# A change to a kernel

A Trainium2 kernel in Tile for eight cores. Each change is traced through the code before it is run; then its result is given, and at the end why.

## The inputs

From the reference program:

~~~python
D_MODEL = 1024
BATCH = 1
SEQ = 1024
DEPTH = 1
FFN_HIDDEN = 2816
H_A = 4
DK_A = 128
DV_A = 256
CONV_W = 4
CHUNK = 64
H_B = 8
DH_B = 128
SB_BLOCK = 128
PLE_DIM = 256
LN_EPS = 1e-5
DEEPNORM_ALPHA = (2 * DEPTH) ** 0.25
DEEPNORM_BETA = (8 * DEPTH) ** -0.25
A_QK_W = 2 * H_A * DK_A
A_V_W = H_A * DV_A
A_O_W = H_A * DV_A
B_QKV_W = 3 * H_B * DH_B
GATE_W = 2 * D_MODEL
SPLIT_IDX = list(np.cumsum([A_QK_W, A_V_W, A_O_W, H_A, H_A, B_QKV_W]))
N_IN = A_QK_W + A_V_W + A_O_W + 2 * H_A + B_QKV_W + GATE_W
kernel_name = "hybrid_mlstm_stickbreaking_macaron_deepnorm"
_drawn_inputs = setup_float32
def setup_float32(seed: int = 0) -> dict:
    key = jax.random.key(0)
    ks = jax.random.split(key, 20)
    f32 = jnp.float32
    def dense(k, shape, fan_in, scale=1.0):
        return jax.random.normal(k, shape, f32) * (scale * fan_in ** -0.5)
    x = jax.random.normal(ks[0], (BATCH, SEQ, D_MODEL), f32)
    p = jax.random.normal(ks[1], (DEPTH, BATCH, SEQ, PLE_DIM), f32)
    ln_g = 1.0 + 0.02 * jax.random.normal(ks[2], (DEPTH, 4, D_MODEL), f32)
    ln_b = 0.02 * jax.random.normal(ks[3], (DEPTH, 4, D_MODEL), f32)
    ffn_wg = dense(ks[4], (DEPTH, 2, D_MODEL, FFN_HIDDEN), D_MODEL)
    ffn_wu = dense(ks[5], (DEPTH, 2, D_MODEL, FFN_HIDDEN), D_MODEL)
    ffn_wd = dense(ks[6], (DEPTH, 2, FFN_HIDDEN, D_MODEL), FFN_HIDDEN, DEEPNORM_BETA)
    w_in = dense(ks[7], (DEPTH, D_MODEL, N_IN), D_MODEL)
    b_in = 0.01 * jax.random.normal(ks[8], (DEPTH, N_IN), f32)
    b_forget = jnp.linspace(3.0, 6.0, H_A, dtype=f32)[None, :] + 0.1 * jax.random.normal(ks[9], (DEPTH, H_A), f32)
    conv_w = dense(ks[10], (DEPTH, CONV_W, A_QK_W), CONV_W)
    conv_b = 0.01 * jax.random.normal(ks[11], (DEPTH, A_QK_W), f32)
    mh_norm_g = 1.0 + 0.02 * jax.random.normal(ks[12], (DEPTH, H_A, DV_A), f32)
    w_branch_a = dense(ks[13], (DEPTH, A_V_W, D_MODEL), A_V_W)
    w_branch_b = dense(ks[14], (DEPTH, H_B * DH_B, D_MODEL), H_B * DH_B)
    w_mix_out = dense(ks[15], (DEPTH, D_MODEL, D_MODEL), D_MODEL, DEEPNORM_BETA)
    w_ple = dense(ks[16], (DEPTH, PLE_DIM, D_MODEL), PLE_DIM, DEEPNORM_BETA)
    w_ple_gate = dense(ks[17], (DEPTH, D_MODEL, D_MODEL), D_MODEL)
    b_ple_gate = 0.01 * jax.random.normal(ks[18], (DEPTH, D_MODEL), f32)
    return {"x": x, "p": p, "ln_g": ln_g, "ln_b": ln_b, "ffn_wg": ffn_wg, "ffn_wu": ffn_wu,
            "ffn_wd": ffn_wd, "w_in": w_in, "b_in": b_in, "b_forget": b_forget, "conv_w": conv_w,
            "conv_b": conv_b, "mh_norm_g": mh_norm_g, "w_branch_a": w_branch_a,
            "w_branch_b": w_branch_b, "w_mix_out": w_mix_out, "w_ple": w_ple,
            "w_ple_gate": w_ple_gate, "b_ple_gate": b_ple_gate}
def setup_float32(seed=0):
    import zlib
    import numpy as np
    out = dict(_drawn_inputs(seed))
    spreads = {}
    factors = {'b_in': 6.098, 'conv_b': 8.0, 'mh_norm_g': 31.255, 'b_ple_gate': 57.248}
    for name, (base, spread) in spreads.items():
        noise = np.random.default_rng([zlib.crc32(name.encode()), seed]).standard_normal(out[name].shape)
        drawn = base * np.exp(spread * noise) if base else spread * noise
        out[name] = __import__('jax').numpy.asarray(drawn.astype(out[name].dtype))
    for name, factor in factors.items():
        out[name] = (out[name] * factor).astype(out[name].dtype)
    return out
def setup_inputs():
    return {k: jnp.asarray(v).astype(jnp.bfloat16) for k, v in setup_float32(0).items()}
~~~

## The kernel

This version passes the check below. Lines that stand in the diff are not repeated here, as marked.

~~~python
import concourse.bass as bass
import concourse.tile as tile
from concourse import mybir
from concourse.libnrt import PhysicalAddress, get_dma_mask_from_physical, logical_to_physical_core_id
from concourse.kernels.custom_comms.operand import DstId, remote_transfer
AF = mybir.ActivationFunctionType
OP = mybir.AluOpType
ET = mybir.EngineType
BF = mybir.dt.bfloat16
F32 = mybir.dt.float32
ALPHA = 2.0 ** 0.25
EPS = 1e-5
HID = 2816
NEG = -1e30
TOK = ("core_a", "core_b", "hbm")
GROUPS = [list(range(8))]
WSLOTS = 12
def input_shard_spec():
    return {"x": (None, ("core_a", "core_b"), None), "p": (None, None, TOK, None)}
class K:
    def __init__(self, tc, ins, outs):
        self.tc, self.nc, self.ins, self.out = tc, tc.nc, ins, outs[0]
        self.hold = None
    def psum(self):
        return self.pp.tile([128, 512], F32, name="mm", tag="mm")
    def acc(self):
        return self.pp.tile([128, 512], F32, name="acc", tag="acc", bufs=2)
    def psumT(self):
        return self.pp.tile([128, 1024], BF, name="pt", tag="mm")
    def b2(self, name, shape, dt=BF):
        return self.sp.tile(shape, dt, name=name, tag="b2", bufs=15)
    def f4(self, name, shape, dt=F32):
        return self.sp.tile(shape, dt, name=name, tag="f4", bufs=4)
    def wslot(self):
        return self.wp.tile([128, 4096], BF, name="w", tag="w")
    def load(self, dst, src):
        i = self.nc.sync.dma_start(out=dst, in_=src)
        if self.hold is not None:
            self.tc.add_manual_dep(i.ins, self.hold.ins.name, mybir.DependencyInfo(
                mybir.DependencyClass.Sync, mybir.DependencyReason.DATA), reason="after the exchange")
        return i
    def load_w(self, src, k, n):
        v = self.wslot()[:, : k * n].rearrange("p (k n) -> p k n", k=k)
        self.load(v, src.rearrange("(k p) n -> p k n", p=128))
        return v
    def ffn_load(self, i, t0, nt):
        ins = self.ins
        wg = ins["ffn_wg"][0, i].rearrange("(k p) n -> p k n", p=128)
        wu = ins["ffn_wu"][0, i].rearrange("(k p) n -> p k n", p=128)
        wd = ins["ffn_wd"][0, i].rearrange("(k p) n -> p k n", p=128)
        gu, down = [], []
        for c in range(0, nt, 2):
            m = min(2, nt - c)
            t = self.wslot()
            g = t[:, 0:m * 1024].rearrange("p (k n) -> p k n", k=8)
            u = t[:, 2048:2048 + m * 1024].rearrange("p (k n) -> p k n", k=8)
            self.load(g, wg[:, :, bass.ds((t0 + c) * 128, m * 128)])
            self.load(u, wu[:, :, bass.ds((t0 + c) * 128, m * 128)])
            gu.append((c, m, g, u))
        for c in range(0, nt, 4):
            m = min(4, nt - c)
            d = self.wslot()[:, 0:m * 1024].rearrange("p (k n) -> p k n", k=m)
            self.load(d, wd[:, bass.ds(t0 + c, m), :])
            down += [d[:, j, :] for j in range(m)]
        return gu, down
    def ffn_up(self, gu, nt, xT, N):
        nc = self.nc
        hT = self.sp.tile([128, nt, N], BF, name="hT", tag="hT", bufs=1)
        for c, m, g, u in gu:
            pg, pu = self.psum(), self.psum()
            for ps, w in ((pg, g), (pu, u)):
                for h in range(m):
                    for k in range(8):
                        nc.tensor.matmul(ps[:, h * N:(h + 1) * N], w[:, k, h * 128:(h + 1) * 128], xT[:, k, :],
                                         start=(k == 0), stop=(k == 7))
            sg = self.sp.tile([128, 512], BF, name="sg", tag="sg", bufs=2)
            nc.scalar.activation(sg[:, :m * N], pg[:, :m * N], AF.Silu)
            nc.vector.tensor_mul(hT[:, c:c + m, :].rearrange("p a b -> p (a b)"), sg[:, :m * N], pu[:, :m * N])
        return hT
    def ffn_down(self, hT, down, b, acc):
        accs = [acc(), acc()]
        for n in range(2):
            for h, w in enumerate(down):
                self.nc.tensor.matmul(accs[n][:], hT[:, h, b * 128:(b + 1) * 128], w[:, n * 512:(n + 1) * 512],
                                      start=(h == 0), stop=(h == len(down) - 1))
        return accs
    def stats(self, r, accs, res, scale):
        nc = self.nc
        st = self.sp.tile([128, 2, 6], F32, name="st", tag="st", bufs=2)
        mv = self.sp.tile([128, 2], F32, name="mv", tag="mv", bufs=2)
        rs = self.sp.tile([128, 1], F32, name="rs", tag="rs", bufs=2)
        for n in range(2):
            sl = slice(n * 512, (n + 1) * 512)
# ... lines 94 to 101 stand in the diff
        r = self.f4("r", [128, 1024])
        mv, rs = self.stats(r, [a[:] for a in accs], res, scale)
        xn = self.b2("xn", [128, 1024])
        xT = self.b2("xT", [128, 8, 128])
# ... lines 106 to 122 stand in the diff
        t = self.f4("resid", [128, 1024])
        nc.vector.scalar_tensor_tensor(t[:], xn[:], ALPHA, self.gb[:, li, :], OP.mult, OP.mult)
        nc.vector.scalar_tensor_tensor(t[:], self.gb[:, 4 + li, :], ALPHA, t[:], OP.mult, OP.add)
        return t
    def exchange(self, out, in_, pattern, repeat):
        tc = self.tc
        with tc.collective(replica_groups=GROUPS, shared_outs=[out[:]], sems=1) as cc:
            (recv,) = cc.sems
            kw = dict(repeat=pattern) if repeat else dict(rearrange=pattern)
            inc = cc.remote_dma_broadcast_einops(out[:], in_[:], remote_sem=recv, **kw)
            cc.wait_inc(recv, inc, acquire=[out[:]])
        return cc.last_trigger
    def to_pair(self, out, in_):
        tc = self.tc
        with tc.collective(replica_groups=GROUPS, shared_outs=[out], sems=2) as cc:
            recv, entered = cc.sems
            inc = cc.remote_sem_update_broadcast(entered).ins.remote_sem_inc()
            for arm in tc.SwitchCoreId([ET.Pool], n=128):
                me = arm.pa.phys
                to = logical_to_physical_core_id(arm.logical ^ 1, arm.node_id_4, trn_type="TRN2")
                pa = PhysicalAddress.from_phys(to)
                cc.remote_dma_fused([remote_transfer(dst_ids=[DstId(rid=pa.rid, pnc=pa.pnc)],
                                                     dma_engine_mask=get_dma_mask_from_physical(me, to),
                                                     remote_sem=recv.sem, src=in_, dst=out)])
            cc.wait_inc(recv, 16, acquire=[out])
            cc.wait_inc(entered, inc, acquire=[out])
    def consts(self):
        nc, cp, ins = self.nc, self.cp, self.ins
        ident = self.ident = cp.tile([128, 128], BF, name="ident")
        identf = self.identf = cp.tile([128, 128], F32, name="identf")
        ones_f = self.ones_f = cp.tile([128, 128], F32, name="ones_f")
        ones_b = self.ones_b = cp.tile([128, 128], BF, name="ones_b")
        nones = self.nones = cp.tile([128, 128], BF, name="nones")
        self.mhalf = cp.tile([128, 4], F32, name="mhalf")
        nc.vector.memset(self.mhalf[:], -0.5)
        nc.vector.memset(ones_f[:], 1.0)
        nc.vector.memset(ones_b[:], 1.0)
        nc.vector.memset(nones[:], -1.0)
        def sel(out, in_, op, fill, mult=1, pat=-1, n=128):
# ... lines 162 to 167 stand in the diff
        sel(self.ntri[:], nones[:], OP.is_ge, 0.0, mult=1, pat=-1)
        zero = cp.tile([128, 128], BF, name="zero")
        nc.vector.memset(zero[:], 0.0)
        self.mstrict = cp.tile([128, 128], BF, name="mstrict")
        sel(self.mstrict[:], zero[:], OP.is_gt, NEG, mult=-1, pat=1)
        self.mincl = cp.tile([128, 128], BF, name="mincl")
        sel(self.mincl[:], zero[:], OP.is_ge, NEG, mult=-1, pat=1)
        self.selb = cp.tile([4, 4, 128], BF, name="selb")
        nc.vector.memset(self.selb[:], 1.0)
        nc.gpsimd.affine_select(out=self.selb[:], in_=self.selb[:], pattern=[[-1, 4], [0, 128]], compare_op=OP.is_equal,
                                fill=0.0, base=0, channel_multiplier=1)
        self.selc = cp.tile([8, 8, 128], F32, name="selc")
        nc.vector.memset(self.selc[:], 1.0)
        nc.gpsimd.affine_select(out=self.selc[:], in_=self.selc[:], pattern=[[-1, 8], [0, 128]], compare_op=OP.is_equal,
# ... lines 182 to 227 stand in the diff
        self.gb = self.cp.tile([128, 8, 1024], BF, name="gb")
        for l in range(4):
            self.load(self.gb[:, l, :], self.ins["ln_g"][0, l:l + 1, :].broadcast_to([128, 1024]))
            self.load(self.gb[:, 4 + l, :], self.ins["ln_b"][0, l:l + 1, :].broadcast_to([128, 1024]))
    def gate_load(self, c0):
        w = self.ins["w_in"][0]
        return [self.load_w(w[:, c0 + h * 512:c0 + h * 512 + 512], 8, 512) for h in range(2)]
    def gatesT(self, ws, b0, name):
# ... lines 236 to 250 stand in the diff
             tc.tile_pool(name="sb", bufs=1) as self.sp, tc.tile_pool(name="ps", bufs=6, space=bass.MemoryType.PSUM) as self.pp:
            self.body()
    def body(self):
        tc, nc, ins = self.tc, self.nc, self.ins
        cp, sp = self.cp, self.sp
        pid = self.pid = nc.partition_id()
        odd = pid % 2
        x = [self.b2("x%d" % b, [128, 1024]) for b in range(2)]
        nc.sync.dma_start(out=x[1][:], in_=ins["x"][0, bass.ds(128 - odd * 128, 128), :])
        nc.sync.dma_start(out=x[0][:], in_=ins["x"][0, bass.ds(odd * 128, 128), :])
        gu, down = self.ffn_load(0, odd * 11, 11)
        self.consts()
        x0T = self.f4("x0T", [128, 8, 256], BF)
        for b in (1, 0):
            pt = self.psumT()
            for k in range(8):
                nc.tensor.transpose(pt[:, k * 128:(k + 1) * 128], x[b][:, k * 128:(k + 1) * 128], self.ident[:])
            eng = nc.vector.tensor_copy if b == 0 else nc.scalar.copy
# ... lines 269 to 278 stand in the diff
        nc.scalar.copy(snd[:, 0:512], accs[0][:])
        nc.vector.tensor_copy(snd[:, 512:1024], accs[1][:])
        self.to_pair(rcv[:], snd[:])
        nc.vector.scalar_tensor_tensor(res0[:], rcv[:], 0.5, res0[:], OP.mult, OP.add)
        accs = self.ffn_down(hT, down, 0, self.psum)
        xn, self.x1T = self.ln(accs, res0, 0.5, 0)
        X = cp.tile([128, 8, 8, 128], BF, name="X", tag="X")
        self.hold = self.exchange(X[:].rearrange("p r k t -> p r (k t)"), self.x1T[:].rearrange("p k t -> p (k t)"), "R p f -> S p R f", True)
        sgo = self.gatesT(wo, 0, "sgo")
        for k in range(8):
            nc.vector.tensor_scalar(sgo[:, k, :], sgo[:, k, :], 1.0, self.mhg[:, k:k + 1], OP.add, OP.mult)
        wga, wgb = self.gate_load(6152), self.gate_load(7176)
        self.gb_load()
        br = {n: [self.load_w(ins[n][0][:, h * 512:h * 512 + 512], 8, 512) for h in range(2)] for n in ("w_branch_a", "w_branch_b")}
        wmix = [self.load_w(ins["w_mix_out"][0][:, n * 512:(n + 1) * 512], 8, 512) for n in range(2)]
        res1 = self.residual(xn, 0)
        wqk, wv = wh
        vb = self.b2("vb", [128, 8, 128])
        va = sp.tile([128, 8, 129], BF, name="va")
        gif = sp.tile([128, 8, 8], F32, name="gif")
        nc.vector.memset(va[:, :, 128:129], 1.0)
        for j in range(8):
            ps = self.psum()
            for k in range(8):
                nc.tensor.matmul(ps[:, 0:264], X[:, j, k, :], wv[:, k, :], start=(k == 0), stop=(k == 7))
            nc.vector.tensor_add(gif[:, j, :], ps[:, 256:264], self.brow[:, 256:264])
            nc.vector.tensor_add(vb[:, j, :], ps[:, 0:128], self.brow[:, 0:128])
            nc.vector.tensor_add(va[:, j, 0:128], ps[:, 128:256], self.brow[:, 128:256])
        def projT(c, evac):
            for th in range(2):
                ps = self.psum()
# ... lines 310 to 316 stand in the diff
                u = uu[:, i, :]
                nc.vector.memset(u[:, 0:3], 0.0)
# ... lines 319 to 325 stand in the diff
                    ps = self.psum()
                    for j in range(4):
                        nc.tensor.matmul(ps[:], dg[:, j, :], u[:, th * 512 + j:th * 512 + j + 512], start=(j == 0), stop=(j == 3))
                    nc.scalar.activation(o[:, th * 512:(th + 1) * 512], ps[:], AF.Silu, bias=self.cols[:, 100 + i:101 + i])
                if sc != 1.0:
                    nc.vector.tensor_scalar(o[:], o[:], sc, None, OP.mult)
                qk.append(o)
# ... lines 333 to 350 stand in the diff
        for n in range(2):
            for k in range(8):
                nc.tensor.matmul(accs[n][:], mT[:, k, :], wmix[n][:, k, :], start=(k == 0), stop=(k == 7))
        xn, x2T = self.ln(accs, res1, 0.5, 1)
        gu, down = self.ffn_load(1, 0, 22)
        hT = self.ffn_up(gu, 22, x2T, 128)
        res2 = self.residual(xn, 1)
        accs = self.ffn_down(hT, down, 0, self.acc)
        pin = self.b2("pin", [128, 256])
        nc.sync.dma_start(out=pin[:], in_=ins["p"][0, 0])
        wple = self.load_w(ins["w_ple"][0], 2, 1024)
        wpg = [self.load_w(ins["w_ple_gate"][0][:, n * 512:(n + 1) * 512], 8, 512) for n in range(2)]
        xn, x3T = self.ln(accs, res2, 0.5, 2)
        pt = self.psumT()
        pT = self.b2("pT", [128, 2, 128])
        for k in range(2):
            nc.tensor.transpose(pt[:, k * 128:(k + 1) * 128], pin[:, k * 128:(k + 1) * 128], self.ident[:])
        nc.vector.tensor_copy(pT[:].rearrange("p a b -> p (a b)"), pt[:, 0:256])
        pple = self.f4("pple", [128, 1024])
        for n in range(2):
            ps = self.psum()
            sl = slice(n * 512, (n + 1) * 512)
            for k in range(2):
                nc.tensor.matmul(ps[:], pT[:, k, :], wple[:, k, sl], start=(k == 0), stop=(k == 1))
            nc.vector.tensor_copy(pple[:, sl], ps[:])
        res3 = self.residual(xn, 2)
        sg = self.f4("plg", [128, 1024])
        for n in range(2):
            sl = slice(n * 512, (n + 1) * 512)
            ps = self.psum()
            for k in range(8):
                nc.tensor.matmul(ps[:], x3T[:, k, :], wpg[n][:, k, :], start=(k == 0), stop=False)
            nc.tensor.matmul(ps[:], self.ones_b[0:1, :], self.bpg[:, sl], start=False, stop=True)
            nc.scalar.activation(sg[:, sl], ps[:], AF.Tanh, scale=0.5)
            nc.vector.scalar_tensor_tensor(sg[:, sl], sg[:, sl], 1.0, pple[:, sl], OP.add, OP.mult)
        r = res3
        mv, rs = self.stats(r, [sg[:, 0:512], sg[:, 512:1024]], res3, 0.5)
        nc.vector.tensor_scalar(r[:], r[:], mv[:, 0:1], rs[:], OP.subtract, OP.mult)
        nc.vector.tensor_mul(r[:], r[:], self.gb[:, 3, :])
        o = self.b2("o", [128, 1024])
        nc.vector.tensor_add(o[:], r[:], self.gb[:, 7, :])
        every = cp.tile([128, 8, 1024], BF, name="every", tag="X")
        self.exchange(every, o, "R p f -> S p R f", True)
        nc.sync.dma_start(out=self.out[0].rearrange("(r p) f -> p r f", p=128), in_=every[:])
    def head_load(self):
        src = self.ins["w_in"][0].rearrange("(k p) n -> p k n", p=128)
        h128, a128 = self.pid * 128, (self.pid // 2) * 128
        wv = self.wslot()[:, 0:8 * 264].rearrange("p (k n) -> p k n", k=8)
        for i, off in enumerate((h128 + 5128, h128 + 1024)):
            self.load(wv[:, :, i * 128:(i + 1) * 128], src[:, :, bass.ds(off, 128)])
        self.load(wv[:, :, 256:264], src[:, :, 3072:3080])
        wqk = self.wslot()[:].rearrange("p (c k n) -> p c k n", c=4, k=8)
        for i, off in ((2, a128), (3, a128 + 512), (0, h128 + 3080), (1, h128 + 4104)):
            self.load(wqk[:, i], src[:, :, bass.ds(off, 128)])
        return wqk, wv
    def t8(self, name, w=8, p=128, dt=F32):
        return self.sp.tile([p, w], dt, name=name)
    def mlstm_gates(self, gif):
        nc, sp, pid, t8 = self.nc, self.sp, self.pid, self.t8
        a = pid // 2
        gi, gf, lf = t8("gi"), t8("gf"), t8("lf")
# ... lines 412 to 417 stand in the diff
        tot, inc, F, av = t8("tot"), t8("inc"), t8("Fc"), t8("av")
        nc.vector.tensor_copy(tot[:], ps[:, 8:16])
        nc.vector.tensor_tensor_scan(inc[:], self.ones_f[:, 0:8], tot[:], 0.0, OP.mult, OP.add)
        nc.vector.tensor_sub(inc[:], inc[:], tot[:])
        nc.vector.tensor_add(F[:], ps[:, 0:8], inc[:])
        nc.vector.tensor_add(av[:], gi[:], F[:])
        ps = self.psum()
        nc.tensor.transpose(ps[0:8, 0:128], av[:], self.identf[:])
        aT, Ml, M, nM = t8("aT", 128, 8), t8("Ml", 128, 8), t8("M", 128, 8), t8("nM", 128, 8)
        nc.vector.tensor_copy(aT[:], ps[0:8, 0:128])
        nc.vector.tensor_tensor_scan(Ml[:], aT[:], aT[:], 0.0, OP.max, OP.max)
        ps = self.psum()
        nc.tensor.matmul(ps[0:1, 0:8], Ml[:, 127:128], self.identf[0:8, 0:8], start=True, stop=True)
        prow, tm = t8("prow", 9, 1), t8("tm", 8, 1)
        nc.vector.memset(prow[:, 0:1], 0.0)
        nc.vector.tensor_copy(tm[:], ps[0:1, 0:8])
        nc.vector.tensor_tensor_scan(prow[:, 1:9], tm[:], tm[:], 0.0, OP.max, OP.max)
        ps = self.psum()
        nc.tensor.matmul(ps[:, 0:9], self.ones_f[0:1, :], prow[:], start=True, stop=True)
        PB = t8("PB", 9)
        nc.vector.tensor_copy(PB[:], ps[:, 0:9])
        ps = self.psum()
        nc.tensor.matmul(ps[0:8, 0:1], prow[:, 0:8], self.ones_f[0:1, 0:1], start=True, stop=True)
        pc = t8("pc", 1, 8)
        nc.vector.tensor_copy(pc[:], ps[0:8, 0:1])
        nc.vector.tensor_scalar(M[:], Ml[:], pc[:], None, OP.max)
        nc.vector.tensor_scalar(nM[:], M[:], -1.0, None, OP.mult)
        ps = self.psum()
        nc.tensor.transpose(ps[:, 0:8], M[:], self.identf[0:8, 0:8])
        Mc, ex = t8("Mc"), t8("ex", 32)
        nc.vector.tensor_copy(Mc[:], ps[:, 0:8])
        nc.vector.tensor_sub(ex[:, 0:8], PB[:, 0:8], Mc[:])
        nc.vector.tensor_sub(ex[:, 8:16], F[:], Mc[:])
# ... lines 451 to 459 stand in the diff
        D = self.f4("D", [128, 1024])
        P = self.b2("P", [128, 1024])
        for g in range(2):
            pm, pS = self.psum(), self.psum()
            for cc in range(4):
                c, sl = 4 * g + cc, slice(cc * 128, (cc + 1) * 128)
                gs = slice(c * 128, (c + 1) * 128)
                nc.tensor.matmul(pm[:, sl], self.selc[:, c, :], nM[:], start=True, stop=False)
                nc.tensor.matmul(pm[:, sl], self.ident[:], self.mincl[:], start=False, stop=True)
                nc.tensor.matmul(pS[:, sl], kaT[:, gs], qaT[:, gs], start=True, stop=True)
            for cc in range(4):
                c, sl = 4 * g + cc, slice(cc * 128, (cc + 1) * 128)
                nc.scalar.activation(D[:, c * 128:(c + 1) * 128], pm[:, sl], AF.Exp, bias=av[:, c:c + 1])
            nc.vector.tensor_mul(P[:, g * 512:(g + 1) * 512], D[:, g * 512:(g + 1) * 512], pS[:])
        pt = self.psumT()
        for c in range(8):
# ... lines 476 to 506 stand in the diff
        ya = self.b2("ya", [128, 8, 128])
        nc.vector.tensor_mul(ya[:], num[:, :, 0:128], den[:].unsqueeze(2).broadcast_to([128, 8, 128]))
        return ya
    PIECES = [(th, i) for th in (1, 0) for i in range(4 * th + 3, -1, -1)]
    @staticmethod
    def piece(th, i):
        t0 = max(128 * i, 512 * th)
        return t0 - 512 * th, slice(t0, 512 * th + 512), 128 * i >= 512 * th
    def sb_keep(self, qT, kT):
        nc = self.nc
        S = self.cp.tile([128, 12, 512], BF, name="S", tag="X")
        for n, (th, i) in enumerate(self.PIECES):
            o, ts, diag = self.piece(th, i)
            pz = self.psum()
            nc.tensor.matmul(pz[:, o:512], kT[:, 128 * i:128 * i + 128], qT[:, ts], start=True, stop=not diag, skip_group_check=True)
            if diag:
# ... lines 523 to 529 stand in the diff
        accO = None
        for n, (th, i) in enumerate(self.PIECES):
            o, ts, diag = self.piece(th, i)
            first = 0 if th == 1 else 8
            if n == first:
                accO = self.acc()
            pr = self.psum()
# ... lines 537 to 551 stand in the diff
        st = sp.tile([128, 4, 6], F32, name="hst")
        mv = sp.tile([128, 4, 2], F32, name="hmv")
        rs = sp.tile([128, 4], F32, name="hrs")
        yn = self.b2("yn", [128, 1024])
        y = yar[:].rearrange("p (h s) d -> p h (s d)", s=2)
        for h in range(4):
            nc.vector.bn_stats(st[:, h, :], y[:, h, :])
        for h in range(4):
            nc.vector.bn_aggr(mv[:, h, :], st[:, h, :])
        nc.vector.tensor_scalar_add(rs[:], mv[:, :, 1], EPS)
        nc.gpsimd.tensor_tensor(rs[:], rs[:], self.mhalf[:], OP.pow)
        for h in range(4):
            nc.vector.tensor_scalar(yn[:, h * 256:(h + 1) * 256], y[:, h, :], mv[:, h, 0:1], rs[:, h:h + 1], OP.subtract, OP.mult)
        pt = self.psumT()
        for k in range(8):
            nc.tensor.transpose(pt[:, k * 128:(k + 1) * 128], yn[:, k * 128:(k + 1) * 128], self.ident[:])
        yaT = self.b2("yaT", [128, 8, 128])
        nc.vector.tensor_mul(yaT[:].rearrange("p a b -> p (a b)"), pt[:], sgo[:].rearrange("p a b -> p (a b)"))
        return yaT
    def merge(self, yaT, ybT, sga, sgb, br):
        nc = self.nc
        mA = self.f4("mA", [128, 8, 128])
        mT = self.b2("mT", [128, 8, 128])
        fl = lambda t, half: t[:, half * 4:half * 4 + 4, :].rearrange("p a b -> p (a b)")
        for yT, wn, sg in ((yaT, "w_branch_a", sga), (ybT, "w_branch_b", sgb)):
            for half, w in enumerate(br[wn]):
                ps = self.psum()
                for m in range(4):
                    for k in range(8):
                        nc.tensor.matmul(ps[:, m * 128:(m + 1) * 128], w[:, k, m * 128:(m + 1) * 128], yT[:, k, :],
                                         start=(k == 0), stop=(k == 7))
                if sg is sga:
                    nc.vector.scalar_tensor_tensor(fl(mA, half), fl(sg, half), 1.0, ps[:], OP.add, OP.mult)
                else:
                    t = self.b2("mtmp", [128, 512], F32)
                    nc.vector.scalar_tensor_tensor(t[:], fl(sg, half), 1.0, ps[:], OP.add, OP.mult)
                    nc.vector.tensor_add(fl(mT, half), fl(mA, half), t[:])
        return mT
def kernel(tc, ins, outs):
    K(tc, ins, outs).run()
~~~

## The check

Each version is built for the chip and then run in the instruction-level simulator with its race detector on. The run must end, and the outputs must be finite and agree with the reference within bounds. A version can fail by a data race, a semaphore race, a deadlock, NaN or inf, wrong values, a read of memory that it has not written, or a refusal by the build. The simulator fills memory that was never written with NaN and refuses most reads of bytes that still belong to an earlier tile. Tile gives a tile its slot at its first write; tiles of one tag take their slots in the order in which the code first writes them, while other ready work may be reordered; a deadlock over slots is found when the kernel is built.

## Change 1, to the kernel above

~~~diff
--- before.py
+++ after.py
@@ -94,8 +94,7 @@
             nc.vector.scalar_tensor_tensor(r[:, sl], accs[n], scale, res[:, sl], OP.mult, OP.add)
             nc.vector.bn_stats(st[:, n, :], r[:, sl])
         nc.vector.bn_aggr(mv[:], st[:])
-        nc.vector.tensor_scalar_add(mv[:, 1:2], mv[:, 1:2], EPS)
-        nc.gpsimd.tensor_tensor(rs[:], mv[:, 1:2], self.mhalf[:, 0:1], OP.pow)
+        nc.gpsimd.scalar_tensor_tensor(rs[:], mv[:, 1:2], EPS, self.mhalf[:, 0:1], OP.add, OP.pow)
         return mv, rs
     def ln(self, accs, res, scale, li):
         nc = self.nc
@@ -106,17 +105,18 @@
         for n in range(2):
             sl = slice(n * 512, (n + 1) * 512)
             nc.vector.tensor_scalar(xn[:, sl], r[:, sl], mv[:, 0:1], rs[:], OP.subtract, OP.mult)
-            pt = self.psumT()
-            for k in range(4):
-                kk = n * 4 + k
-                nc.tensor.transpose(pt[:, k * 128:(k + 1) * 128], xn[:, kk * 128:(kk + 1) * 128], self.ident[:])
-            for k in range(4):
-                kk = n * 4 + k
-                g, b = self.cols[:, 8 * li + kk:8 * li + kk + 1], self.cols[:, 32 + 8 * li + kk:33 + 8 * li + kk]
-                if k % 2:
-                    nc.scalar.activation(xT[:, kk, :], pt[:, k * 128:(k + 1) * 128], AF.Identity, bias=b, scale=g)
-                else:
-                    nc.vector.tensor_scalar(xT[:, kk, :], pt[:, k * 128:(k + 1) * 128], g, b, OP.mult, OP.add)
+            for h in range(2):
+                pt = self.psumT()
+                for k in range(2):
+                    kk = n * 4 + h * 2 + k
+                    nc.tensor.transpose(pt[:, k * 128:(k + 1) * 128], xn[:, kk * 128:(kk + 1) * 128], self.ident[:])
+                for k in range(2):
+                    kk = n * 4 + h * 2 + k
+                    g, b = self.cols[:, 8 * li + kk:8 * li + kk + 1], self.cols[:, 32 + 8 * li + kk:33 + 8 * li + kk]
+                    if h == 0:
+                        nc.scalar.activation(xT[:, kk, :], pt[:, k * 128:(k + 1) * 128], AF.Identity, bias=b, scale=g)
+                    else:
+                        nc.vector.tensor_scalar(xT[:, kk, :], pt[:, k * 128:(k + 1) * 128], g, b, OP.mult, OP.add)
         return xn, xT
     def residual(self, xn, li):
         nc = self.nc
@@ -162,6 +162,7 @@
             nc.gpsimd.affine_select(out=out, in_=in_, pattern=[[pat, n]], compare_op=op, fill=fill, base=0, channel_multiplier=mult)
         sel(ident[:], ones_b[:], OP.is_equal, 0.0)
         sel(identf[:], ones_f[:], OP.is_equal, 0.0)
+        self.small_loads()
         self.triU = cp.tile([128, 128], F32, name="triU")
         sel(self.triU[:], ones_f[:], OP.is_ge, 0.0, mult=-1, pat=1)
         self.ntri = cp.tile([128, 128], BF, name="ntri")
@@ -182,46 +183,43 @@
                                 fill=0.0, base=0, channel_multiplier=1)
     def small_loads(self):
         nc, cp, ins = self.nc, self.cp, self.ins
-        pid = self.pid
-        a128 = (pid // 2) * 128
-        h128 = pid * 128
-        rows = self.b2("rows", [128, 128])
+        a128, h128 = (self.pid // 2) * 128, self.pid * 128
+        rows = self.rows = self.b2("rows", [128, 128])
         nc.vector.memset(rows[:], 0.0)
-        dma = nc.gpsimd.dma_start
+        b_in = ins["b_in"][0]
+        dma = nc.scalar.dma_start
         def put(r0, n, src):
             dma(out=rows[r0:r0 + n, :], in_=src)
         put(0, 32, ins["ln_g"][0].rearrange("l (k c) -> (l k) c", c=128))
         put(32, 32, ins["ln_b"][0].rearrange("l (k c) -> (l k) c", c=128))
-        b_in = ins["b_in"]
         put(88, 8, ins["mh_norm_g"][0].rearrange("h (k c) -> (h k) c", c=128))
-        put(96, 1, b_in[:, bass.ds(h128 + 3080, 128)])
-        put(97, 1, b_in[:, bass.ds(h128 + 4104, 128)])
-        put(98, 1, b_in[:, bass.ds(a128, 128)])
-        put(99, 1, b_in[:, bass.ds(a128 + 512, 128)])
-        put(100, 1, ins["conv_b"][:, bass.ds(a128, 128)])
-        put(101, 1, ins["conv_b"][:, bass.ds(a128 + 512, 128)])
-        put(102, 4, ins["conv_w"][0, :, bass.ds(a128, 128)])
-        put(106, 4, ins["conv_w"][0, :, bass.ds(a128 + 512, 128)])
+        put(96, 2, b_in[3080:5128].rearrange("(r c) -> r c", r=2)[:, bass.ds(h128, 128)])
+        put(98, 2, b_in[0:1024].rearrange("(r c) -> r c", r=2)[:, bass.ds(a128, 128)])
+        put(100, 2, ins["conv_b"][0].rearrange("(r c) -> r c", r=2)[:, bass.ds(a128, 128)])
+        put(102, 8, ins["conv_w"][0].rearrange("w (r c) -> (w r) c", r=2)[:, bass.ds(a128, 128)])
+        dma = nc.gpsimd.dma_start
+        self.br = cp.tile([1, 264], BF, name="br")
+        dma(out=self.br[:, 0:128], in_=ins["b_in"][:, bass.ds(h128 + 5128, 128)])
+        dma(out=self.br[:, 128:256], in_=ins["b_in"][:, bass.ds(h128 + 1024, 128)])
+        dma(out=self.br[:, 256:264], in_=ins["b_in"][:, 3072:3080])
+        self.bfg = cp.tile([1, 4], BF, name="bfg")
+        dma(out=self.bfg[:], in_=ins["b_forget"][:, :])
+        self.gbias = cp.tile([4, 6, 128], BF, name="gbias")
+        dma(out=self.gbias[:, 0:2, :], in_=b_in[2048:3072].rearrange("(h m c) -> m h c", m=4, c=128))
+        dma(out=self.gbias[:, 2:6, :], in_=b_in[6152:8200].rearrange("(h m c) -> m h c", m=4, c=128))
+        self.bpg = cp.tile([1, 1024], BF, name="bpg")
+        dma(out=self.bpg[:], in_=ins["b_ple_gate"][:, :])
+    def small_cols(self):
+        nc, cp = self.nc, self.cp
         pt = self.psumT()
-        nc.tensor.transpose(pt[:, 0:128], rows[:], self.ident[:])
+        nc.tensor.transpose(pt[:, 0:128], self.rows[:], self.ident[:])
         self.cols = cp.tile([128, 128], F32, name="cols")
         nc.vector.tensor_copy(self.cols[:], pt[:, 0:128])
-        br = cp.tile([1, 264], BF, name="br")
-        dma(out=br[:, 0:128], in_=b_in[:, bass.ds(h128 + 5128, 128)])
-        dma(out=br[:, 128:256], in_=b_in[:, bass.ds(h128 + 1024, 128)])
-        dma(out=br[:, 256:264], in_=b_in[:, 3072:3080])
-        bfg = cp.tile([1, 4], BF, name="bfg")
-        dma(out=bfg[:], in_=ins["b_forget"][:, :])
-        ps = self.psum()
-        nc.tensor.matmul(ps[:, 0:264], self.ones_b[0:1, :], br[:], start=True, stop=False, skip_group_check=True)
-        nc.tensor.matmul(ps[:, 260:264], self.ones_b[0:1, :], bfg[:], start=False, stop=True, skip_group_check=True)
+        ps = self.psum()
+        nc.tensor.matmul(ps[:, 0:264], self.ones_b[0:1, :], self.br[:], start=True, stop=False, skip_group_check=True)
+        nc.tensor.matmul(ps[:, 260:264], self.ones_b[0:1, :], self.bfg[:], start=False, stop=True, skip_group_check=True)
         self.brow = cp.tile([128, 264], F32, name="brow")
         nc.vector.tensor_copy(self.brow[:], ps[:, 0:264])
-        self.bpg = cp.tile([1, 1024], BF, name="bpg")
-        dma(out=self.bpg[:], in_=ins["b_ple_gate"][:, :])
-        self.gbias = cp.tile([4, 6, 128], BF, name="gbias")
-        dma(out=self.gbias[:, 0:2, :], in_=b_in[0, 2048:3072].rearrange("(h m c) -> m h c", m=4, c=128))
-        dma(out=self.gbias[:, 2:6, :], in_=b_in[0, 6152:8200].rearrange("(h m c) -> m h c", m=4, c=128))
         self.mhg = cp.tile([128, 8], F32, name="mhg")
         nc.vector.tensor_scalar(self.mhg[:], self.cols[:, 88:96], 0.5, None, OP.mult)
     def gb_load(self):
@@ -236,15 +234,18 @@
         nc = self.nc
         out = self.b2(name, [128, 8, 128])
         for half, w in enumerate(ws):
-            ps = self.psum()
-            for m in range(4):
-                for k in range(8):
-                    nc.tensor.matmul(ps[:, m * 128:(m + 1) * 128], w[:, k, m * 128:(m + 1) * 128], self.x1T[:, k, :],
-                                     start=(k == 0 and m == 0), stop=False, skip_group_check=True)
-            nc.tensor.matmul(ps[:], self.gbias[:, b0 + half, :], self.selb[:].rearrange("p a b -> p (a b)"),
-                             start=False, stop=True, skip_group_check=True)
-            nc.scalar.activation(out[:, half * 4:half * 4 + 4, :].rearrange("p a b -> p (a b)"), ps[:], AF.Tanh, scale=0.5)
+            self.gate_half(w, b0 + half, out, half)
         return out
+    def gate_half(self, w, bi, out, half):
+        nc = self.nc
+        ps = self.psum()
+        for m in range(4):
+            for k in range(8):
+                nc.tensor.matmul(ps[:, m * 128:(m + 1) * 128], w[:, k, m * 128:(m + 1) * 128], self.x1T[:, k, :],
+                                 start=(k == 0 and m == 0), stop=False, skip_group_check=True)
+        nc.tensor.matmul(ps[:], self.gbias[:, bi, :], self.selb[:].rearrange("p a b -> p (a b)"),
+                         start=False, stop=True, skip_group_check=True)
+        nc.scalar.activation(out[:, half * 4:half * 4 + 4, :].rearrange("p a b -> p (a b)"), ps[:], AF.Tanh, scale=0.5)
     def run(self):
         tc = self.tc
         with tc.tile_pool(name="const", bufs=1) as self.cp, tc.tile_pool(name="wts", bufs=WSLOTS) as self.wp, \
@@ -269,10 +270,10 @@
             eng(x0T[:, :, b * 128:(b + 1) * 128], pt[:].rearrange("p (k t) -> p k t", k=8))
         res0 = self.f4("res0", [128, 1024])
         nc.vector.tensor_scalar(res0[:], x[0][:], ALPHA, None, OP.mult)
-        self.small_loads()
         wo = self.gate_load(2048)
         wh = self.head_load()
         hT = self.ffn_up(gu, 11, x0T, 256)
+        self.small_cols()
         snd = self.b2("snd", [128, 1024])
         rcv = self.b2("rcv", [128, 1024])
         accs = self.ffn_down(hT, down, 1, self.acc)
@@ -310,7 +311,9 @@
                 for k in range(8):
                     nc.tensor.matmul(ps[:], wqk[:, c, k, :], X[:, 4 * th:4 * th + 4, k, :], start=(k == 0), stop=(k == 7))
                 evac(th, ps)
+        mg = self.mlstm_gates(gif)
         with tc.manual_schedule(engines={ET.Activation}):
+            mst = next(mg)
             qk = []
             uu = sp.tile([128, 2, 1028], BF, name="uu", tag="hT", bufs=1)
             for i, sc in ((0, 1.0), (1, 128.0 ** -0.5)):
@@ -319,7 +322,7 @@
                 projT(2 + i, lambda th, ps: nc.vector.tensor_scalar(u[:, 3 + th * 512:515 + th * 512], ps[:], self.cols[:, 98 + i:99 + i], None, OP.add))
                 dg = sp.tile([128, 4, 128], BF, name="dg%d" % i)
                 for j in range(4):
-                    c = 102 + 4 * i + j
+                    c = 102 + 2 * j + i
                     nc.vector.tensor_scalar(dg[:, j, :], self.ident[:], self.cols[:, c:c + 1], None, OP.mult)
                 o = self.b2("qa%d" % i, [128, 1024])
                 for th in range(2):
@@ -333,18 +336,22 @@
             qaT, kaT = qk
             qT = self.b2("qT", [128, 1024])
             kT = self.b2("kT", [128, 1024])
-            mst = self.mlstm_gates(gif)
+            mst = next(mg)
+            num = self.mlstm_a(qaT, kaT, va, mst)
             projT(0, lambda th, ps: nc.vector.tensor_scalar(qT[:, th * 512:(th + 1) * 512], ps[:], self.cols[:, 96:97], 128.0 ** -0.5, OP.add, OP.mult))
             projT(1, lambda th, ps: nc.vector.tensor_scalar(kT[:, th * 512:(th + 1) * 512], ps[:], self.cols[:, 97:98], None, OP.add))
-            S = self.sb_keep(qT, kT)
-            ya = self.mlstm(qaT, kaT, va, mst)
+            ya = self.mlstm_b(num, mst)
             yar = self.b2("yar", [128, 8, 128])
             self.exchange(yar, ya, "R P S F -> S P R F", False)
-            yb = self.sba(qT, kT, vb, S)
+            S = self.sb_keep(qT, kT)
+            sga = self.b2("sga", [128, 8, 128])
+            sgb = self.b2("sgb", [128, 8, 128])
+            fill = {3: lambda: self.gate_half(wga[0], 2, sga, 0), 6: lambda: self.gate_half(wga[1], 3, sga, 1)}
+            yb = self.sba(qT, kT, vb, S, fill)
             ybr = self.b2("ybr", [128, 8, 128])
             self.exchange(ybr, yb, "R P S F -> S P R F", False)
-            sga = self.gatesT(wga, 2, "sga")
-            sgb = self.gatesT(wgb, 4, "sgb")
+            for h in range(2):
+                self.gate_half(wgb[h], 4 + h, sgb, h)
         yaT = self.headnorm(yar, sgo)
         mT = self.merge(yaT, ybr, sga, sgb, br)
         accs = [self.acc(), self.acc()]
@@ -412,6 +419,7 @@
         nc.vector.tensor_copy(gi[:], gif[:, :, bass.ds(a, 1)])
         nc.vector.tensor_copy(gf[:], gif[:, :, bass.ds(a + 4, 1)])
         nc.scalar.activation(lf[:], gf[:], AF.Softplus, scale=-1.0)
+        yield None
         ps = self.psum()
         nc.tensor.matmul(ps[:, 0:8], self.triU[:], lf[:], start=True, stop=True)
         nc.tensor.matmul(ps[:, 8:16], self.ones_f[:], lf[:], start=True, stop=True)
@@ -451,9 +459,9 @@
         nc.vector.tensor_scalar(ex[:, 8:16], ex[:, 8:16], 80.0, None, OP.min)
         nc.vector.tensor_sub(ex[:, 16:24], av[:], PB[:, 1:9])
         nc.vector.tensor_sub(ex[:, 24:32], PB[:, 0:8], PB[:, 1:9])
-        return av, nM, ex
-    def mlstm(self, qaT, kaT, va, mst):
-        nc, sp, t8 = self.nc, self.sp, self.t8
+        yield av, nM, ex
+    def mlstm_a(self, qaT, kaT, va, mst):
+        nc, sp = self.nc, self.sp
         av, nM, ex = mst
         nc.scalar.activation(ex[:], ex[:], AF.Exp)
         w, em, u, dec = (ex[:, 8 * i:8 * i + 8] for i in range(4))
@@ -476,31 +484,38 @@
             nc.tensor.transpose(pt[:, c * 128:(c + 1) * 128], kaT[:, c * 128:(c + 1) * 128], self.ident[:])
         kw = self.b2("kw", [128, 8, 128])
         nc.vector.tensor_mul(kw[:], pt[:].rearrange("p (c d) -> p c d", c=8), u.unsqueeze(2).broadcast_to([128, 8, 128]))
+        groups = [(0, 3), (3, 6), (6, 8)]
+        C = self.f4("C", [128, 7, 129])
+        Cb = self.b2("Cb", [128, 7, 129])
+        for c0, c1 in groups:
+            pU = self.psum()
+            for c in range(c0, min(c1, 7)):
+                nc.tensor.matmul(pU[:, (c - c0) * 129:(c - c0 + 1) * 129], kw[:, c, :], va[:, c, :], start=True, stop=True)
+            for c in range(c0, min(c1, 7)):
+                U = pU[:, (c - c0) * 129:(c - c0 + 1) * 129]
+                if c == 0:
+                    nc.vector.tensor_copy(C[:, 0, :], U)
+                else:
+                    nc.vector.scalar_tensor_tensor(C[:, c, :], C[:, c - 1, :], dec[:, c:c + 1], U, OP.mult, OP.add)
+                nc.gpsimd.tensor_copy(Cb[:, c, :], C[:, c, :])
         num = sp.tile([128, 8, 129], F32, name="num", tag="hT", bufs=1)
-        C = [sp.tile([128, 129], F32, name="C%d" % i) for i in range(2)]
-        Cb = None
-        for c in range(8):
-            gs = slice(c * 128, (c + 1) * 128)
-            pi = self.psum()
-            nc.tensor.matmul(pi[:, 0:129], P[:, gs], va[:, c, :], start=True, stop=True)
-            if c == 0:
-                nc.vector.tensor_copy(num[:, c, :], pi[:, 0:129])
-            else:
-                px = self.psum()
-                nc.tensor.matmul(px[:, 0:129], qaT[:, gs], Cb[:], start=True, stop=True)
-                nc.vector.tensor_scalar(num[:, c, :], px[:, 0:129], w[:, c:c + 1], None, OP.mult)
-                nc.vector.tensor_add(num[:, c, :], num[:, c, :], pi[:, 0:129])
-            if c < 7:
-                pU = self.psum()
-                nc.tensor.matmul(pU[:, 0:129], kw[:, c, :], va[:, c, :], start=True, stop=True)
-                new = C[(c + 1) % 2]
-                if c == 0:
-                    nc.vector.tensor_copy(new[:], pU[:, 0:129])
-                else:
-                    nc.vector.scalar_tensor_tensor(new[:], C[c % 2][:], dec[:, c:c + 1], pU[:, 0:129], OP.mult, OP.add)
-                Cb = sp.tile([128, 129], BF, name="Cb", tag="Cb", bufs=2)
-                nc.vector.tensor_copy(Cb[:], new[:])
-        den = t8("den")
+        for c0, c1 in groups:
+            f = lambda t: t[:, 0:(c1 - c0) * 129].rearrange("p (c d) -> p c d", d=129)
+            pi, px = self.psum(), self.psum()
+            for c in range(c0, c1):
+                nc.tensor.matmul(f(pi)[:, c - c0, :], P[:, c * 128:(c + 1) * 128], va[:, c, :], start=True, stop=True)
+            for c in range(max(c0, 1), c1):
+                nc.tensor.matmul(f(px)[:, c - c0, :], qaT[:, c * 128:(c + 1) * 128], Cb[:, c - 1, :], start=True, stop=True)
+            if c0 == 0:
+                nc.vector.tensor_copy(num[:, 0, :], f(pi)[:, 0, :])
+            x = max(c0, 1)
+            nc.vector.tensor_mul(num[:, x:c1, :], f(px)[:, x - c0:, :], w[:, x:c1].unsqueeze(2).broadcast_to([128, c1 - x, 129]))
+            nc.vector.tensor_add(num[:, x:c1, :], num[:, x:c1, :], f(pi)[:, x - c0:, :])
+        return num
+    def mlstm_b(self, num, mst):
+        nc = self.nc
+        em = mst[2][:, 8:16]
+        den = self.t8("den")
         nc.vector.scalar_tensor_tensor(den[:], num[:, :, 128], -1.0, num[:, :, 128], OP.mult, OP.max)
         nc.vector.tensor_max(den[:], den[:], em)
         nc.vector.reciprocal(den[:], den[:])
@@ -523,7 +538,7 @@
                 nc.tensor.matmul(pz[:, o:o + 128], self.ident[:], self.mstrict[:], start=False, stop=True, skip_group_check=True)
             nc.scalar.activation(S[:, n, o:512], pz[:, o:512], AF.Softplus)
         return S
-    def sba(self, qT, kT, vb, S):
+    def sba(self, qT, kT, vb, S, fill):
         nc, sp = self.nc, self.sp
         yb = self.b2("yb", [128, 8, 128])
         ybf = yb[:].rearrange("p a b -> p (a b)")
@@ -537,15 +552,24 @@
             nc.tensor.matmul(pr[:, o:512], kT[:, 128 * i:128 * i + 128], qT[:, ts], start=True, stop=False, skip_group_check=True)
             if diag:
                 nc.tensor.matmul(pr[:, o:o + 128], self.ident[:], self.mstrict[:], start=False, stop=False, skip_group_check=True)
-            for j in range(first, n):
-                oj = self.piece(*self.PIECES[j])[0]
-                nc.tensor.matmul(pr[:, oj:512], self.nones[:], S[:, j, oj:512], start=False, stop=False, skip_group_check=True)
+            if n > first:
+                nc.tensor.matmul(pr[:, ro:512], self.nones[:], run[:, ro:512], start=False, stop=False, skip_group_check=True)
             nc.tensor.matmul(pr[:, o:512], self.ntri[:], S[:, n, o:512], start=False, stop=True, skip_group_check=True)
+            if n == first:
+                run, ro = S[:, n, :], o
+            elif i > 0:
+                new = self.b2("run", [128, 512])
+                nc.vector.tensor_add(new[:, ro:512], run[:, ro:512], S[:, n, ro:512])
+                if o < ro:
+                    nc.vector.tensor_copy(new[:, o:ro], S[:, n, o:ro])
+                run, ro = new, o
             W = sp.tile([128, 512], BF, name="W", tag="W", bufs=3)
             nc.scalar.activation(W[:, o:512], pr[:, o:512], AF.Exp)
             nc.tensor.matmul(accO[:, o:512], vb[:, i, :], W[:, o:512], start=(n == first), stop=(i == 0), skip_group_check=True)
             if i == 0:
                 nc.vector.tensor_copy(ybf[:, 512 * th:512 * th + 512], accO[:])
+            if n in fill:
+                fill[n]()
         return yb
     def headnorm(self, yar, sgo):
         nc, sp = self.nc, self.sp
~~~

### Trace

1. Inventory, in diff order.
 - `stats`: one Pool `scalar_tensor_tensor` replaces a DVE add and a Pool pow; touches `mv`, `rs`, `mhalf`.
 - `ln`: four `psumT` tiles (tag "mm") of two transposes each replace two of four; evacuation is split by `h`.
 - `consts`: calls `small_loads` after `ident`/`identf`.
 - `small_loads`: `rows` (tag "b2") is filled by merged DMAs from the ACT queue; `br`, `bfg`, `gbias`, `bpg` by Pool DMAs. `small_cols` does the transpose, `brow` and `mhg`.
 - `gatesT` gains helper `gate_half`.
 - `body`: generator `mg`; conv column index changes; `mlstm_a`/`mlstm_b` split; `sb_keep` moves later; gate halves go inside `sba`.
 - `mlstm_a`: states in `C` ("f4") and `Cb` ("b2"), three chunk groups.
 - `sba`: running sum `run` in "b2".

2. `nc.gpsimd.scalar_tensor_tensor(rs[:], mv[:, 1:2], EPS, self.mhalf[:, 0:1], OP.add, OP.pow)`. The operand order used elsewhere is out, in0, scalar, in1, op0, op1, so this is (var + eps)^-0.5, as before. Is it legal on Pool? All operands are SBUF fp32 [128,1], so the rule that GpSimd cannot reach PSUM is met, and `pow` already runs on Pool. Whether this opcode is accepted there the Trainium skill does not say; this stays a small open risk. `mv` is no longer edited in place, and its other reader uses column 0 only.

3. `ln`, with n=1, h=1: kk = 4+2+0, 4+2+1 = 6, 7. With n=0, h=0: 0, 1. All eight `xT` slices are written once. `pt` columns 0..255 are written before reading. Each `pt` is one bank and has one evacuating engine. With six "mm" banks and two "acc", eight banks in all, `accs` in the first `ln` uses two "mm", leaving four for `pt`. No lack of banks.

4. Does anything in `small_loads` read too early? `self.pid` is set in `body` before `self.consts()`. `rows` gets a full memset and then DMAs, ordered by the tile's dependency tracking. First readers after `small_cols`: of `cols`, `ln` 0; of `mhg`, with `sgo`, later; of `brow`, after the exchange. `ffn_up` and `ffn_down` use none of them. `self.br`, `self.bfg` are written by the Pool DMAs and read in `small_cols` under those names; `self.br` collides with no method.

5. Row addresses. `b_in[3080:5128]` as 2 x 1024: rows 96, 97 start at 3080+h128 and 4104+h128, the old addresses. `b_in[0:1024]` as 2 x 512 gives a128 and a128+512; `conv_b` likewise. `conv_w[0]` is [4,1024]; `(w r) c` has strides 1024 and 512, which merge into one stride of 512, eight rows: row 102+2w+r. The old layout was 102+4i+j. The reader is now `c = 102 + 2 * j + i`: j=0,i=0 gives 102; j=2,i=1 gives 107; j=3,i=1 gives 109. They agree. Rows 88..95 keep their load, and 64..87 and 110..127 stay zero.

6. The generator. The first `next(mg)` writes `gi`, `gf`, `lf`; the second runs from `ps = self.psum()` to `yield av, nM, ex`. The first value of `mst` is None and is overwritten before `mlstm_a`. ACT is scheduled by hand, in code order: Softplus, then the conv Silus, then the exponentials. Every ACT producer stands ahead of its consumer in code, so no ACT instruction waits on a later one.

7. `mlstm_a` states. Groups (0,3), (3,6), (6,8). Group 0: c=0,1,2 at columns 0, 129, 258, end 387 of 512. Group 2: c=6 only, from `min(c1, 7)`. Each matmul is a closed group; a later `start=True` in the same bank clears bits but not data, as the Trainium skill's PSUM page states, so finished regions survive. C[0]=U0, C[1]=C[0]*dec1+U1, C[6]=C[5]*dec6+U6, the old recurrence. Chunk c reads `Cb[:, c - 1, :]`, the state after chunk c-1; the largest read is 6, which is written. Each DVE operation has at most one PSUM input (U).

8. `num`. For c0=0, x=1: `f(px)[:, 1:, :]` covers chunks 1 and 2, both written; column block 0 of `px` is never read, and `num[:, 0]` comes from `pi`. For c0=3, x=3: three chunks. For c0=6, `f` spans 258 columns, two chunks. The `w` broadcast is [128, c1-x, 129], matching. `tensor_mul` and `tensor_add` each take one PSUM input. The lambda uses c0, c1 of its own trip.

9. `mlstm_b` takes `em = mst[2][:, 8:16]`. Is that before or after the exponential? `nc.scalar.activation(ex[:], ex[:], AF.Exp)` works in place, and `mlstm_a` runs first, so it is the same slice as old `em`.

10. Sizes. `C` is 7*129*4 = 3612 bytes, under the 4096 of "f4"; `Cb` is 1806, under the 2048 of "b2". `num` is 4128, under the 5632 that `hT` already needs. Old `C0`, `C1`, `Cb` are gone. "f4" live together: `res1`, `D`, `C`, three of four.

11. `run`. `PIECES` n=0: th=1, i=7, o=384: `run`=S[0], ro=384. n=1: i=6, o=256; the matmul subtracts `run` over 384:512, then `new[384:512]` is a sum and `new[256:384]` a copy of S[1], ro=256. n=2: o=128. n=3: o=0. n=4..6: o=ro=0, sum only. n=7: i=0, reads `run` = S[0..6], makes no new one. n=8 resets to S[8], ro=384; n=11 ends. Since o never exceeds ro, every read column of S[n] and `run` was written, and `pr[:, ro:512]` lies inside the started range.

12. Does bf16 `run` cost accuracy? Entries are sums of up to seven softplus values, so rounding is about 0.01 each. It appears only from n=first+2 on, where the block sums of later keys already put the exponent far below zero for most queries. For columns 256:384, `new` is an exact copy at first. The effect on the output is small.

13. "b2", fifteen slots. In `sba` the live ones are `x1T`, `sgo`, `vb`, `qT`, `kT`, `yar`, `sga`, two or three `run`, `yb`, then `ybr` and `sgb`: about twelve. During `mlstm_a`: `x1T`, `sgo`, `vb`, two `qk`, `P`, `kw`, `Cb`, then `qT`, `kT`, `ya`, `yar`, also about twelve. Early: `x` pair, `rows`, `snd`, `rcv`, few. No cycle over slots appears.

14. The fill at n=3 and n=6 takes a fresh "mm" bank; `accO` lies in "acc", so `gate_half`'s start cannot clear its bits. `wga` halves are released earlier than before, and weight load order is unchanged. `S` takes tag "X" after both `projT` reads of X, which stand above `sb_keep`. The collectives keep the order `ya`, then `yb`.

15. Weighing. Data flow, indices, banks and slots hold on the printed lines. The riskiest new access is the growing `run`, closed by `nc.vector.tensor_copy(new[:, o:ro], S[:, n, o:ro])`. The residual doubts are the Pool opcode and the omitted lines. The forecast is a pass.

Verdict before the run: it passes the check (chance of passing: 84 in 100).

### Result

The version was refused by the build.

~~~text
ValueError: I-644: Engine Pool is invalid for TensorScalarPtr instruction. Must be DVE. A scalar_tensor_tensor runs only on the Vector engine (DVE), and the compiler refuses the program. Use nc.vector.scalar_tensor_tensor
~~~

## Trying a fix

The message says that engine Pool is invalid for a TensorScalarPtr instruction, the form a `scalar_tensor_tensor` takes, and that only the Vector engine may run it. Change 1 wrote one such call on Pool, in `stats`: `nc.gpsimd.scalar_tensor_tensor(rs[:], mv[:, 1:2], EPS, self.mhalf[:, 0:1], OP.add, OP.pow)`. Step 2 left the opcode open; shapes and operand order are not at issue. A repair has to supply (variance + EPS)^-0.5 in forms the engines take. Renaming the engine to vector would put `pow` where no printed line runs it. The unmodified kernel built with the add on Vector and a Pool `tensor_tensor` for `pow`, as `headnorm` still does, so that pair returns. The other printed `scalar_tensor_tensor` calls are all on `nc.vector`.

~~~diff
--- before.py
+++ after.py
@@ -95,5 +95,6 @@
             nc.vector.bn_stats(st[:, n, :], r[:, sl])
         nc.vector.bn_aggr(mv[:], st[:])
-        nc.gpsimd.scalar_tensor_tensor(rs[:], mv[:, 1:2], EPS, self.mhalf[:, 0:1], OP.add, OP.pow)
+        nc.vector.tensor_scalar_add(mv[:, 1:2], mv[:, 1:2], EPS)
+        nc.gpsimd.tensor_tensor(rs[:], mv[:, 1:2], self.mhalf[:, 0:1], OP.pow)
         return mv, rs
     def ln(self, accs, res, scale, li):
~~~

Both restored instructions stood in the version that passed, and all their operands are SBUF columns, so the refusal should end. No tile, slot or bank is added; the later readers use column 0 of `mv` and `rs`, and the add touches column 1 only. The remaining risk is a second fault that the refusal hid: the order of "b2" slots around `run`, the rounding of the bf16 sum, or a line left out. A pass is likely. Chance of passing: 86 in 100.

The patched version passed the check.

The run confirms that the refusal is gone and that the rest of change 1, carried along, meets the check; no run tested those hunks singly, and the patched version was not run on a chip. The patch cures the fault. It gives up the fused add and `pow` in `stats`, along with leaving `mv` unedited.

## Why change 1 failed

The rule comes from the message: a `scalar_tensor_tensor` is accepted on the Vector engine only, whatever ALU operations it carries. Before the change, `stats` was protected by its split: the add was a Vector `tensor_scalar_add`, and Pool received `pow` inside a `tensor_tensor`, an opcode accepted there.

On a chip. The build refuses this version, so no program exists and nothing reaches a chip.

The trace in hindsight. Step 2 went wrong. It quoted the deciding line, asked "Is it legal on Pool?" and then leaned on "`pow` already runs on Pool". That shows only that the ALU operation is accepted inside a `tensor_tensor`; the opcode had changed. The doubt was left as "a small open risk", and the forecast went to a pass. The printed code gave a warning: every other printed `scalar_tensor_tensor` is on `nc.vector`, and both `stats` before the change and `headnorm` split the add from the `pow`, with only the `pow` on Pool. That pattern suggests the limit without proving it; the build's rule settles it.

Step 15 weighed the risks wrongly: it called the growing `run` the riskiest new access and left the Pool opcode as a residual doubt. The patched version keeps `run` as change 1 wrote it and passes.

To carry over. When a change moves or fuses work into an opcode new to an engine, check that engine against that opcode itself: a `scalar_tensor_tensor` is accepted on the Vector engine only, even if its ALU operation already runs on Pool inside a `tensor_tensor`.
